# A change to a kernel

A Trainium2 kernel in raw Bass for eight cores. Each change is traced through the code before it is run; then its result is given, and at the end why.

## The inputs

From the reference program:

~~~python
D_MODEL = 1024
BATCH = 16
SEQ = 2048
DEPTH = 1
EPS = 1e-6
POOL_WINDOWS = (2, 4, 8, 16)
N_POOL_GROUPS = len(POOL_WINDOWS)
POOL_WIDTH = D_MODEL // 2
POOL_GC = POOL_WIDTH // N_POOL_GROUPS
HEAD_DIM = 64
N_Q_HEADS = (D_MODEL // 2) // HEAD_DIM
N_KV_HEADS = 2
GROUP = N_Q_HEADS // N_KV_HEADS
ATTN_WIDTH = N_Q_HEADS * HEAD_DIM
KV_WIDTH = N_KV_HEADS * HEAD_DIM
WINDOW = 128
BLOCK = 128
NEG_INF = -1e30
ROPE_THETA = 500000.0
ROT_DIM = HEAD_DIM // 4
N_BRANCHES = 2
GATE_WIDTH = N_BRANCHES * D_MODEL
IN_SPLITS = (POOL_WIDTH, POOL_WIDTH + ATTN_WIDTH, POOL_WIDTH + ATTN_WIDTH + KV_WIDTH,
             POOL_WIDTH + ATTN_WIDTH + 2 * KV_WIDTH)
IN_WIDTH = POOL_WIDTH + ATTN_WIDTH + 2 * KV_WIDTH + GATE_WIDTH
D_FF = 4 * D_MODEL
def setup_inputs(seed: int = 0) -> dict:
    key = jax.random.key(seed)
    ks = jax.random.split(key, 16)
    nrm = jax.random.normal
    f32 = jnp.float32
    def gain(k):
        return 1.0 + 0.1 * nrm(k, (DEPTH, D_MODEL), f32)
    return {
        "x": nrm(ks[0], (BATCH, SEQ, D_MODEL), f32),
        "g_mix_pre": gain(ks[1]),
        "w_in": nrm(ks[2], (DEPTH, D_MODEL, IN_WIDTH), f32) * D_MODEL ** -0.5,
        "b_in": 0.02 * nrm(ks[3], (DEPTH, IN_WIDTH), f32),
        "w_pool": nrm(ks[4], (DEPTH, N_POOL_GROUPS, POOL_GC, POOL_GC), f32) * POOL_GC ** -0.5,
        "pool_scale": 1.0 + 0.1 * nrm(ks[5], (DEPTH, POOL_WIDTH), f32),
        "attn_sinks": 0.5 * nrm(ks[6], (DEPTH, N_Q_HEADS), f32),
        "w_branch_pool": nrm(ks[7], (DEPTH, POOL_WIDTH, D_MODEL), f32) * POOL_WIDTH ** -0.5,
        "w_branch_attn": nrm(ks[8], (DEPTH, ATTN_WIDTH, D_MODEL), f32) * ATTN_WIDTH ** -0.5,
        "w_out": nrm(ks[9], (DEPTH, D_MODEL, D_MODEL), f32) * D_MODEL ** -0.5,
        "g_mix_post": gain(ks[10]),
        "g_mlp_pre": gain(ks[11]),
        "w_up": nrm(ks[12], (DEPTH, D_MODEL, D_FF), f32) * D_MODEL ** -0.5,
        "w_down": nrm(ks[13], (DEPTH, D_FF, D_MODEL), f32) * D_FF ** -0.5,
        "g_mlp_post": gain(ks[14]),
    }
~~~

## The kernel

This version passes the check below. Parts that the changes do not touch are left out, as marked.

~~~python
import contextlib
import numpy as np
import concourse.bass as bass
import concourse.mybir as mybir
from concourse.bass_utils import run_bass_kernel_spmd
F32 = mybir.dt.float32
BF16 = mybir.dt.bfloat16
I32 = mybir.dt.int32
AF = mybir.ActivationFunctionType
ALU = mybir.AluOpType
AX = mybir.AxisListType
NCORES = 8
# ... lines 13 to 16 left out
T = 512
NT = TOK_PER_CORE // T
LAST = NT - 1
EPS = 1e-6
ROPE_THETA = 500000.0
MAGIC = 12582912.0
# ... lines 23 to 30 stand in the diff
        self.known = known
        self.seen = {}
        self.value = {}
        self.sem = {}
    def inc(self, sem, *key, by=1):
        self.value[sem] = self.value.get(sem, 0) + by
        self.seen[(sem,) + key] = (sem, self.value[sem])
        return self.sem[sem], by
    def same(self, sem, *key, as_):
        self.seen[(sem,) + key] = self.seen[as_]
    def ge(self, sem, *key):
        name, value = self.known[(sem,) + key] if self.known is not None else ("c_dve", 1)
        return self.sem[name], value
def build_once(known):
    nc = bass.Bass("TRN2", target_bir_lowering=False, dynamic_dma_scratch_size=4096)
    es = contextlib.ExitStack()
    ev = Events(known)
    inc, same, ge = ev.inc, ev.same, ev.ge
# ... lines 49 to 52 left out
    w_u = din("w_u", [128, 8, 512])
    w_mix = din("w_mix", [8, 128, 3072])
    w_pool = din("w_pool", [128, 4, 128])
    w_out = din("w_out", [128, 8, 1024])
    w_up = din("w_up", [32, 128, 1024])
    w_down = din("w_down", [32, 128, 1024])
# ... lines 59 to 69 left out
    s_wup = scratch("s_wup", [32, 128, 1024], BF16)
    s_wdn = scratch("s_wdn", [32, 128, 1024], BF16)
# ... lines 72 to 83 left out
    def sb(name, shape, dt):
        t = at(name, shape, dt, place[0])
        place[0] = (end[0] + 31) // 32 * 32
        return t
    zone_up = place[0]
    wqkv = sb("wqkv", [128, 8, 768], BF16)
    wu = sb("wu", [128, 8, 512], BF16)
    xin = sb("xin", [128, 2, 1024], F32)
    htok = sb("htok", [128, 2, 1024], BF16)
    up = sb("up", [128, 4, 528], F32)
    ptmp = sb("ptmp", [128, 2, 528], F32)
# ... lines 95 to 101 stand in the diff
    vb = sb("vb", [128, 8, 128], BF16)
    place[0] = zone_up + 65536
    zone_mix = place[0]
    wmix = sb("wmix", [128, 8, 3072], BF16)
    zone_dn = zone_mix + 32768
    hT = sb("hT", [128, 3, 8, 512], BF16)
    wout = sb("wout", [128, 8, 1024], BF16)
# ... lines 109 to 131 left out
    maskp_i = sb("maskp_i", [128, 128], I32)
    maskc = sb("maskc", [128, 128], BF16)
    maskp = sb("maskp", [128, 128], BF16)
    wpool = sb("wpool", [128, 4, 128], BF16)
# ... lines 136 to 144 stand in the diff
    tmpc = sb("tmpc", [128, 16], F32)
    wup = at("wup", [128, 32, 8, 128], BF16, zone_up)
# ... lines 147 to 162 left out
    pa = es.enter_context(nc.psum_tensor("pa", [128, 1024], F32))
    pb = es.enter_context(nc.psum_tensor("pb", [128, 1024], F32))
    ps = es.enter_context(nc.psum_tensor("ps", [128, 2, 2, 256], F32))
    pt = es.enter_context(nc.psum_tensor("pt", [128, 512], F32))
    pv = es.enter_context(nc.psum_tensor("pv", [128, 512], F32))
    ps_bank = [ps[:, n, :, :].rearrange("p a b -> p (a b)") for n in range(2)]
    bank = [pa[:, 0:512], pa[:, 512:1024], pb[:, 0:512], pb[:, 512:1024], ps_bank[0], ps_bank[1], pt[:], pv[:]]
    def bank16(h):
        return bank[h].bitcast(BF16).rearrange("p (j n) -> p j n", j=8)
    pt16 = bank16(6)
    ps_alt = pa[:, :].rearrange("p (k g n) -> p k g n", k=2, g=2)
    tmpn = gt[:].rearrange("p a b n -> p a (b n)")
    diffs = (diff_even, diff_odd)
    wpoolf = gt[:, 0, 0, :].rearrange("p (g c) -> p g c", g=4)
# ... lines 177 to 183 stand in the diff
        ev.sem[name] = es.enter_context(nc.semaphore("d_" + name))
    PRE, POST, MLP, FF = range(4)
# ... lines 186 to 198 stand in the diff
        r0 = n * T + b * 128
        return slice(r0, r0 + 128)
    def x_buffer(n, b):
        return xres[:, b % 2, :] if n < 2 and b >= 2 else xin[:, b % 2, :]
    def x_loaded(n, b):
# ... lines 204 to 212 stand in the diff
        return 0 if t < LAST - 1 or (b + LAST - t) % 2 == 0 else 2
    def sync_program(sp):
        def const(out, in_, sem, key=""):
            with nc.allow_non_contiguous_dma(reason="small constant load"):
                sp.dma_start(out=out, in_=in_).then_inc(*inc(sem, key, by=16))
        def load_x(n, b):
            if n == 1 or n == 2 and b < 2:
                sp.wait_ge(*ge("h", n - 1, b))
            elif n >= 2:
                sp.wait_ge(*ge("h", *divmod(n * 4 + b - 2, 4)))
            sp.dma_start(out=x_buffer(n, b), in_=x_d[rows(n, b), :]).then_inc(*inc(x_loaded(n, b), n, b, by=16))
# ... lines 224 to 230 stand in the diff
            if n >= 3 and b == 0:
                sp.wait_ge(*ge("ga_mm", n - 3, 7))
            s = n % 3
            sp.dma_start_transpose(out=hT[:, s, :, b * 128:(b + 1) * 128], in_=h_d[rows(n, b), :]).then_inc(
                *inc("ht%d" % (s * 4 + b), n, b, by=16))
        def load_res(t, b):
            if t > 0 or b >= 2:
                before = divmod(t * 4 + b - 2, 4)
                sp.wait_ge(*ge("xs%d" % (b % 2), *before))
                sp.wait_ge(*ge("h2", *before))
            else:
                sp.wait_ge(*ge("h", 1, 2 + b))
            sp.dma_start(out=xres[:, b % 2, :], in_=x_d[rows(t, b), :]).then_inc(*inc("rl%d" % (b % 2), t, b, by=16))
        def store_x1(t, b):
            sp.wait_ge(*ge("x1", t, b))
            sp.dma_start(out=x1_d[rows(t, b), :], in_=xres[:, b % 2, :]).then_inc(*inc("xs%d" % (b % 2), t, b, by=16))
        def store_h2(t, b):
# ... lines 248 to 258 stand in the diff
            for b in range(4):
                sp.wait_ge(*ge("hs%d" % (b % 2), t, b))
                sp.dma_start_transpose(out=h2T[:, t % 2, :, b * 128:(b + 1) * 128], in_=h2_d[rows(t, b), :]).then_inc(
                    *inc("h2t%d" % ((t % 2) * 4 + b), t, by=16))
        load_x(0, 0)
        const(gpre[:], g_mix_pre.partition_broadcast(128), "c_gpre")
        for b in range(1, 4):
            load_x(0, b)
# ... lines 267 to 269 left out
        const(wpoolf, w_pool, "c_small", "wpool")
# ... lines 271 to 283 stand in the diff
            if t == LAST - 1:
# ... lines 285 to 287 left out
            if t == LAST:
                sp.wait_ge(*ge("pv_mm", LAST, 7))
                sp.wait_ge(*ge("diff", LAST, 3))
# ... lines 291 to 295 left out
            if t >= 1:
# ... lines 297 to 302 stand in the diff
            if t >= 1:
                store_h2(t - 1, 3)
                load_res(t, 1)
            if t == LAST:
                sp.wait_ge(*ge("ba_mm", LAST, 7))
# ... lines 308 to 318 stand in the diff
                if 0 <= t < LAST and b >= 2:
                    store_h2(t, b - 2)
                if t >= 0 and b >= 2:
                    load_res(t, b)
# ... lines 323 to 327 left out
        sp.wait_ge(*ge("mixn", LAST, 3))
        sp.dma_start(out=gpost2[:], in_=g_mlp_post.partition_broadcast(128)).then_inc(*inc("gpost2", by=16))
# ... lines 330 to 344 left out
        for t in range(NT):
# ... lines 346 to 349 left out
            for b in range(4):
                n = t * 4 + b
                sp.wait_ge(*ge("y", t, b))
                sp.dma_start(out=y_d[rows(t, b), :], in_=xb[:, n % 3, :]).then_inc(*inc("ys%d" % (n % 3), n, by=16))
# ... lines 354 to 357 left out
    def tensor_program(pe):
# ... lines 359 to 362 left out
            freed_by[h] = released
# ... lines 364 to 370 stand in the diff
                lhsT = hT[:, n % 3, k, b * 128:(b + 1) * 128]
                pe.matmul(pb[:, 0:512], lhsT=lhsT, rhs=wqkv[:, k, 0:512], start=k == 0, stop=k == 7)
# ... lines 373 to 379 stand in the diff
                m = pe.transpose(bank16(h)[:, k, :], htok[:, b % 2, k * 128:(k + 1) * 128], ident[:])
            m.then_inc(*inc("h_tr", n, b))
        def qk_transposes(n, b):
            take(6, "qkev", n, b, 1)
            pe.wait_ge(*ge("rope", n, b, 3))
            pe.wait_ge(*ge("qkvp", n, b, 2))
            for g in range(5):
                m = pe.transpose(pt16[:, g, :], qkb[:, b % 2, g * 128:(g + 1) * 128], ident[:])
            m.then_inc(*inc("qk_tr", n, b))
        def pool_in(n, c):
# ... lines 390 to 396 stand in the diff
                m = pe.matmul(bank[in_bank(n, c)], lhsT=wu[:, k, c * 128:(c + 1) * 128], rhs=hT[:, n % 3, k, :], start=k == 0, stop=k == 7)
            m.then_inc(*inc("u_mm", n, c))
        def fuse(fo):
            take(0, "fused", fo)
            if fo == 0:
                pe.wait_ge(*ge("c_dve", "wpool"))
            for g in range(4):
                m = pe.matmul(bank[0][:, g * 128:(g + 1) * 128], lhsT=wpool[:, g, :],
                              rhs=wmix[:, fo, 2048 + g * 128:2048 + (g + 1) * 128], start=True, stop=True)
            m.then_inc(*inc("fuse_mm", fo))
        def scores(a, hs):
            tb, h = divmod(hs, 2)
            gb = block(a, hs)
# ... lines 410 to 426 stand in the diff
        def prob_transposes(a, hs):
            take(6, "ptm", a, hs, 1)
            pe.wait_ge(*ge("pn", a, hs))
            for j in range(4):
                m = pe.transpose(pt16[:, j, :], pn[:, j, :], ident[:])
            m.then_inc(*inc("pt_mm", a, hs))
        def values(a, hs):
            h = hs % 2
            gb = block(a, hs)
            take(7, "yat", a, hs)
            pe.wait_ge(*ge("ptm", a, hs, 1))
            parts = ([(ptp, (gb - 1) % 8)] if gb > 0 else []) + [(ptc, gb % 8)]
            for n, (probs, ks) in enumerate(parts):
                for kv in range(2):
                    r0 = kv * 64
# ... lines 442 to 446 left out
        def gate(t, fo, i):
# ... lines 448 to 451 left out
            for k in range(8):
                c0 = (k * 2 + i) * 128
                m = pe.matmul(bank[2 + i], lhsT=wmix[:, fo, c0:c0 + 128], rhs=hT[:, t % 3, k, :], start=k == 0, stop=k == 7)
            m.then_inc(*inc(name + "_mm", t, fo))
        def branch(t, fo, i):
# ... lines 457 to 464 left out
            for c in range(4):
                c0 = 2048 + (i * 4 + c) * 128
# ... lines 467 to 483 left out
        pe.wait_ge(*ge("c_dve", "ident"))
# ... lines 485 to 490 left out
        for t in range(-1, NT):
            a, n = t + 1, t + 2
            for fo in range(8):
# ... lines 494 to 499 left out
                elif fo == 0:
# ... lines 501 to 506 stand in the diff
                if a < NT and fo > 0:
                    prob_transposes(a, fo - 1)
                if t >= 0:
                    gate(t, fo, 1)
                    branch(t, fo, 0)
# ... lines 512 to 519 stand in the diff
                if a < NT and b == 0:
                    prob_transposes(a, 7)
                if n < NT:
                    if t >= 0 and b > 0:
                        qk_transposes(n, b - 1)
# ... lines 525 to 530 left out
        for t in range(NT):
# ... lines 532 to 542 left out
            for b in range(4):
# ... lines 544 to 547 left out
                for j in range(32):
                    if b == 0:
                        pe.wait_ge(*ge("act", t, j))
                    if t == 0 and b == 0 and j % 4 == 0:
                        pe.wait_ge(*ge("wl%d" % (8 + j // 4)))
# ... lines 553 to 556 left out
    def scalar_program(sc):
        def pre_square(n, b):
# ... lines 559 to 570 stand in the diff
                sc.wait_ge(*ge("diff", n - 1, c))
                sc.wait_ge(*ge("halo", n - 1))
            sc.activation(out=up[:, c, 16:528], in_=bank[in_bank(n, c)], func=AF.Identity, bias=bug[:, c:c + 1]).then_inc(*inc("u", n, c))
        def qk_evict(n, b):
            gb = (n % 4) * 4 + b
            sc.wait_ge(*ge("qk_tr", n, b))
# ... lines 577 to 583 stand in the diff
            if fo >= 2:
                sc.wait_ge(*ge("merged", t, fo - 2))
            elif t > 0:
                sc.wait_ge(*ge("x1", t - 1, 2 + fo))
            sc.activation(out=gt[:, fo % 2, i, :], in_=bank[2 + i], func=AF.Tanh, scale=0.5,
                          bias=bug[:, 4 + i * 8 + fo:5 + i * 8 + fo]).then_inc(*inc(name, t, fo))
        def exps(a, hs):
            sc.wait_ge(*ge("nm", a, hs))
# ... lines 592 to 601 stand in the diff
            if a >= 2 and hs == 0:
                sc.wait_ge(*ge("ba_mm", a - 2, 7))
            sc.copy(out=yattn[:, a % 2, 2 * h:2 * h + 2, tb * 128:(tb + 1) * 128],
                    in_=pv[:, h * 256:(h + 1) * 256].rearrange("p (g q) -> p g q", g=2)).then_inc(*inc("yat", a, hs))
        def fuse(fo):
            sc.wait_ge(*ge("fuse_mm", fo))
            sc.copy(out=wmix[:, fo, 2048:2560], in_=bank[0]).then_inc(*inc("fused", fo))
        def post_square(t, b):
            sc.wait_ge(*ge("wo_mm", t, b))
            if b >= 2:
                sc.wait_ge(*ge("x1", t, b - 2))
            two = pa if wo_pair(t, b) == 0 else pb
            sc.activation(out=tmpn[:, b % 2, :], in_=two[:, :], func=AF.Square, scale=1.0 / 32.0,
                          accum_out=stat(POST, t, b, 0)).then_inc(*inc("postsq", t, b))
        def x1_square(t, b):
            sc.wait_ge(*ge("x1", t, b))
            if t > 0 or b >= 2:
                sc.wait_ge(*ge("hs%d" % (b % 2), *divmod(t * 4 + b - 2, 4)))
            sc.activation(out=h2b[:, b % 2, :], in_=xres[:, b % 2, :], func=AF.Square, scale=1.0 / 32.0,
                          accum_out=stat(MLP, t, b, 0)).then_inc(*inc("x1sq", t, b))
        for name, tab in (("sint", sint), ("cost", cost)):
            sc.wait_ge(*ge("c_dve", name))
            sc.activation(out=tab[:], in_=angt, func=AF.Sin).then_inc(*inc("c_act", name))
        for b in range(4):
            pre_square(0, b)
            if b > 0:
                copy_hT(0, b - 1)
        copy_hT(0, 3)
# ... lines 630 to 637 stand in the diff
                if fo == 0 and t > 0:
# ... lines 639 to 650 stand in the diff
                    fuse(fo)
# ... lines 652 to 654 left out
                    gate(t, fo, 1)
# ... lines 656 to 664 stand in the diff
                if 0 <= t < LAST and b > 0:
                    post_square(t, b - 1)
# ... lines 667 to 673 stand in the diff
                    values(a, 7)
                if 0 <= t < LAST and b > 0:
                    x1_square(t, b - 1)
        for t in range(NT):
            for j in range(32):
# ... lines 679 to 687 left out
                sc.activation(out=rl[:, (t * 32 + j) % 3, :], in_=bank[4 + j % 4], func=AF.Relu).then_inc(*inc("relu", t, j))
            for b in range(4):
# ... lines 690 to 695 left out
                sc.activation(out=tmp2[:, b % 2, :], in_=two[:, :], func=AF.Square, scale=1.0 / 32.0,
                              accum_out=stat(FF, t, b, 0)).then_inc(*inc("ffsq", t, b))
    def vector_program(ve):
        step = [0]
        def after(m):
            step[0] += 1
            m.then_inc(*inc("c_dve", step[0]))
            ve.wait_ge(*ge("c_dve", step[0]))
            return ("c_dve", step[0])
        def norm(n, b):
            ve.wait_ge(*ge("rs", PRE, n, b))
            if n == 0 and b == 0:
                ve.wait_ge(*ge("c_gpre", ""))
            ve.scalar_tensor_tensor(out=htok[:, b % 2, :], in0=x_buffer(n, b), scalar=stat(PRE, n, b, 2), in1=gpre[:],
                                    op0=ALU.mult, op1=ALU.mult).then_inc(*inc("h", n, b))
        def qkv(n, b):
            gb = (n % 4) * 4 + b
# ... lines 713 to 717 left out
            ve.tensor_tensor(out=vb[:, gb % 8, :], in0=pb[:, 640:768], in1=bqkv[:, 640:768], op=ALU.add).then_inc(*inc("qkvp", n, b, 0))
            if n > 0 or b >= 2:
                before = divmod(n * 4 + b - 2, 4)
                ve.wait_ge(*ge("rope", *before, 3))
                ve.wait_ge(*ge("qk_tr", *before))
            heads = pb[:, 0:640].rearrange("p (h d) -> p h d", h=10)
            bias = bqkv[:, 0:640].rearrange("p (h d) -> p h d", h=10)
            ve.tensor_tensor(out=qkrot[:, b % 2, :, :], in0=heads[:, :, 0:16], in1=bias[:, :, 0:16],
                             op=ALU.add).then_inc(*inc("qkvp", n, b, 1))
# ... lines 727 to 747 stand in the diff
                ve.wait_ge(*ge("pv_mm", *divmod(a * 8 + hs - 1, 8)))
            ve.tensor_tensor(out=ptp[:], in0=pt16[:, 0:4, :], in1=maskp[:].unsqueeze(1).broadcast_to([128, 4, 128]),
                             op=ALU.mult).then_inc(*inc("ptm", a, hs, 0))
            ve.tensor_tensor(out=ptc[:], in0=pt16[:, 0:4, :], in1=maskc[:].unsqueeze(1).broadcast_to([128, 4, 128]),
# ... lines 752 to 761 stand in the diff
                ve.wait_ge(*ge(mm, t, fo))
                g = gt[:, fo % 2, i, :]
                ve.scalar_tensor_tensor(out=g, in0=g, scalar=1.0, in1=bank[i], op0=ALU.add, op1=ALU.mult).then_inc(*inc("t12", t, fo, i))
        def post_gain(t, b):
            two = pa if wo_pair(t, b) == 0 else pb
            ve.wait_ge(*ge("postsq", t, b))
            if t == 0 and b == 0:
                ve.wait_ge(*ge("c_gains", ""))
            ve.tensor_tensor(out=tmpn[:, b % 2, :], in0=two[:, :], in1=gpost[:], op=ALU.mult).then_inc(*inc("mixn", t, b))
        def residual(t, b):
            ve.wait_ge(*ge("rs", POST, t, b))
            ve.wait_ge(*ge("mixn", t, b))
            ve.wait_ge(*ge("rl%d" % (b % 2), t, b))
            ve.scalar_tensor_tensor(out=xres[:, b % 2, :], in0=tmpn[:, b % 2, :], scalar=stat(POST, t, b, 2), in1=xres[:, b % 2, :],
                                    op0=ALU.mult, op1=ALU.add).then_inc(*inc("x1", t, b))
# ... lines 777 to 780 left out
        def pool_diff(a, gi):
            w = 2 ** (gi + 1)
            cur = ptmp[:, WIN_LAST[gi], :]
            ve.wait_ge(*ge("win", a, gi, gi))
            diffT = diffs[a % 2]
            if a > 1:
                ve.wait_ge(*ge("bp_mm", a - 2, 7))
            m = ve.scalar_tensor_tensor(out=diffT[:, gi, :], in0=cur[:, 16:528], scalar=1.0 / w, in1=up[:, gi, 16:528],
                                        op0=ALU.mult, op1=ALU.subtract)
            if a % 4 != 0:
                m.then_inc(*inc("diff", a, gi))
                return
            m.then_inc(*inc("win_d", a, gi, 0))
            ve.tensor_tensor(out=tmpc[:, 0:15], in0=cur[:, 16:31], in1=invc[:, gi, 0:15], op=ALU.mult).then_inc(*inc("win_d", a, gi, 1))
            ve.wait_ge(*ge("win_d", a, gi, 1))
            ve.tensor_tensor(out=diffT[:, gi, 0:15], in0=tmpc[:, 0:15], in1=up[:, gi, 16:31], op=ALU.subtract).then_inc(*inc("diff", a, gi))
            ve.wait_ge(*ge("diff", a, gi))
        after(ve.memset(negs[:], NEG))
        ve.wait_ge(*ge("c_pool", "ident"))
        same("c_dve", "ident", as_=after(ve.tensor_copy(out=ident[:], in_=identf)))
        ve.wait_ge(*ge("c_pool", "pos"))
        after(ve.tensor_copy(out=posf, in_=posi))
# ... lines 803 to 805 left out
        c1 = 6.28125
# ... lines 807 to 815 left out
            same("c_dve", name, as_=after(ve.tensor_scalar(out=angt, in0=angt, scalar1=3.1415925, scalar2=-3.1415925,
                                                           op0=ALU.min, op1=ALU.max)))
        for b in range(4):
            norm(0, b)
        ve.wait_ge(*ge("c_pool", "mask"))
        after(ve.tensor_copy(out=maskp_i[:], in_=maskf[:, 0, :]))
        after(ve.tensor_copy(out=maskp[:], in_=maskf[:, 1, :]))
        after(ve.tensor_scalar(out=maskc[:], in0=maskp[:], scalar1=-1.0, scalar2=1.0, op0=ALU.mult, op1=ALU.add))
        after(ve.tensor_scalar(out=nsin[:], in0=sint[:], scalar1=-1.0, scalar2=None, op0=ALU.mult))
        ve.wait_ge(*ge("c_pool", "inv"))
        for gi in range(4):
            after(ve.tensor_copy(out=invc[:, gi, :], in_=invi))
        for gi in range(4):
            after(ve.tensor_scalar(out=invc[:, gi, :], in0=invc[:, gi, :], scalar1=float(2 ** (gi + 1)), scalar2=None, op0=ALU.min))
        after(ve.reciprocal(out=invc[:], in_=invc[:]))
# ... lines 831 to 842 stand in the diff
                if t >= 0 and fo > 0:
                    merge(t, fo - 1)
                if a < NT:
# ... lines 846 to 873 stand in the diff
                if n < NT and t >= 0:
# ... lines 875 to 881 left out
        for t in range(NT):
            for j in range(32):
# ... lines 884 to 888 left out
                ve.wait_ge(*ge("relu", t, j))
# ... lines 890 to 892 left out
                ve.tensor_tensor(out=act[:, j, :], in0=r, in1=r, op=ALU.mult).then_inc(*inc("act", t, j))
            for b in range(4):
# ... lines 895 to 898 left out
                ve.scalar_tensor_tensor(out=tmp2[:, b % 2, :], in0=two[:, :], scalar=stat(FF, t, b, 2), in1=gpost2[:],
                                        op0=ALU.mult, op1=ALU.mult).then_inc(*inc("ffn", t, b))
# ... lines 901 to 908 stand in the diff
            po.tensor_scalar(out=stat(kind, t, b, 1), in0=stat(kind, t, b, 0), scalar1=eps, scalar2=None,
                             op0=ALU.add).then_inc(*inc("rs", kind, t, b, "sum"))
            po.wait_ge(*ge("rs", kind, t, b, "sum"))
            po.tensor_tensor(out=stat(kind, t, b, 2), in0=stat(kind, t, b, 1), in1=mhalf[:], op=ALU.pow).then_inc(*inc("rs", kind, t, b))
        def rope(n, b):
            gb = (n % 4) * 4 + b
            q = b % 2
            rot, ra, rb = qkrot[:, q, :, :], ropea[:, q, :, :], ropeb[:, q, :, :]
            po.wait_ge(*ge("qkvp", n, b, 1))
            po.tensor_tensor(out=ra.rearrange("p h (two d) -> p (h two) d", two=2), in0=rot.rearrange("p h (two d) -> p (h two) d", two=2),
                             in1=cost[:, gb, :].unsqueeze(1).broadcast_to([128, 20, 8]), op=ALU.mult).then_inc(*inc("rope", n, b, 0))
            po.tensor_tensor(out=rb[:, :, 0:8], in0=rot[:, :, 8:16], in1=nsin[:, gb, :].unsqueeze(1).broadcast_to([128, 10, 8]),
                             op=ALU.mult).then_inc(*inc("rope", n, b, 1))
            po.tensor_tensor(out=rb[:, :, 8:16], in0=rot[:, :, 0:8], in1=sint[:, gb, :].unsqueeze(1).broadcast_to([128, 10, 8]),
                             op=ALU.mult).then_inc(*inc("rope", n, b, 2))
# ... lines 924 to 928 left out
        def window(a, gi, st):
            src = up[:, gi, :] if st == 0 else ptmp[:, (WIN_FIRST[gi] + st - 1) % 2, :]
            dst = ptmp[:, (WIN_FIRST[gi] + st) % 2, :]
            sh = 2 ** st
            lo = 2 * sh - 1
            if st == 0:
                po.wait_ge(*ge("u", a, gi))
                if gi == 0:
                    po.wait_ge(*(ge("halo", a - 1) if a > 0 else ge("halo", "zero")))
                    if a > 0:
                        po.wait_ge(*ge("diff", a - 1, 3))
            else:
                po.wait_ge(*ge("win", a, gi, st - 1))
            if gi > 0 and st <= 1:
                po.wait_ge(*ge("diff", a, gi - 1))
            po.tensor_tensor(out=dst[:, lo:528], in0=src[:, lo:528], in1=src[:, lo - sh:528 - sh], op=ALU.add).then_inc(
                *inc("win", a, gi, st))
        def halo(a):
            for gi in range(4):
                po.wait_ge(*ge("diff", a, gi))
# ... lines 949 to 952 left out
        def prob_norm(a, hs):
# ... lines 954 to 971 stand in the diff
        po.wait_ge(*ge("c_pool", "onem"))
        po.affine_select(out=identf, in_=identf, pattern=[[-1, 128]], compare_op=ALU.is_equal, fill=0.0, base=0,
                         channel_multiplier=1).then_inc(*inc("c_pool", "ident"))
        po.affine_select(out=maskf[:, 0, :], in_=maskf[:, 0, :], pattern=[[1, 128]], compare_op=ALU.is_gt, fill=0.0, base=0,
                         channel_multiplier=-1).then_inc(*inc("c_pool", "mask0"))
        po.affine_select(out=maskf[:, 1, :], in_=maskf[:, 1, :], pattern=[[-1, 128]], compare_op=ALU.is_gt, fill=0.0, base=0,
                         channel_multiplier=1).then_inc(*inc("c_pool", "mask"))
        po.iota(posi, pattern=[[128, 16]], base=0, channel_multiplier=1).then_inc(*inc("c_pool", "pos"))
        po.iota(invi, pattern=[[1, 16]], base=1, channel_multiplier=0).then_inc(*inc("c_pool", "inv"))
# ... lines 981 to 999 stand in the diff
                if fo == 0 and t > 0:
# ... lines 1001 to 1017 stand in the diff
                merge(t, 7)
            if a < LAST:
                halo(a)
            for b in range(4):
                if t >= 0 and b > 0:
# ... lines 1023 to 1029 stand in the diff
        root(POST, LAST, 3, "postsq", 4.0 * EPS)
        root(MLP, LAST, 3, "x1sq", EPS)
        for t in range(NT):
            for b in range(4):
                root(FF, t, b, "ffsq", EPS)
                po.wait_ge(*ge("ffn", t, b))
                n = t * 4 + b
                po.wait_ge(*ge("xb%d" % (n % 3), t, b))
                po.tensor_tensor(out=xb[:, n % 3, :], in0=xb[:, n % 3, :], in1=tmp2[:, b % 2, :], op=ALU.add).then_inc(*inc("y", t, b))
# ... lines 1039 to 1088 left out
~~~

## The check

Each version is built for the chip and then run in the instruction-level simulator with its race detector on. The run must end, and the outputs must be finite and agree with the reference within bounds. A version can fail by a data race, a semaphore race, a deadlock, NaN or inf, wrong values, a read of memory that it has not written, or a refusal by the build. The simulator fills memory that was never written with NaN and refuses most reads of bytes that still belong to an earlier tile. The race detector takes semaphore waits and drains, with what follows from them, as order. Queue order serves between TensorE's matmuls and transposes, except in the row-tile case below; on another engine it does not order a compute instruction's write after an earlier compute instruction's read, whatever the distance. It also counts as data races, when nothing orders them, two engines on one PSUM bank and 32-partition quadrant, reads included; two matmuls from different row tiles of one tiling mode into one bank and quadrant; and two Pool instructions in which different Q7 cores both read or both write the same 16 partitions, the cores being counted from each operand's start partition. A wait on an engine's compute instruction covers its earlier compute instructions. Most reads of SBUF or PSUM bytes last written under another tensor's name are refused, padding included.

## Change 1, to the kernel above

~~~diff
--- before.py
+++ after.py
@@ -23,8 +23,8 @@
 NEG = -1e30
 ENGINE_EVENTS = (
     "qkv_mm", "u_mm", "gp_mm", "ga_mm", "bp_mm", "ba_mm", "s_mm", "pt_mm", "pv_mm", "qk_tr", "fuse_mm", "wo_mm", "up_mm", "dn_mm", "h_tr",
-    "presq", "hTc", "u", "qkev", "gp", "ga", "ex", "es", "yat", "fused", "postsq", "x1sq", "relu", "ffsq", "c_act",
-    "h", "qkvp", "cp", "mx", "nm", "nms", "ptm", "den", "rec", "t12", "mixn", "x1", "h2", "diff", "win_d", "act", "ffn", "c_dve",
+    "presq", "hTc", "u", "qkev", "gp", "ga", "ex", "yat", "fused", "postsq", "x1sq", "relu", "ffsq", "c_act",
+    "h", "qkvp", "cp", "sk", "mx", "nm", "ptm", "rec", "t12", "mixn", "x1", "h2", "diff", "win_d", "act", "ffn", "c_dve",
     "rs", "win", "halo", "pn", "merged", "rope", "y", "c_pool")
 class Events:
     def __init__(self, known):
@@ -95,7 +95,7 @@
     diff_even = sb("diff_even", [128, 4, 512], BF16)
     qT = sb("qT", [128, 4, 4, 128], BF16)
     kT = sb("kT", [128, 16 * 128], BF16)
-    prob = sb("prob", [128, 4, 128], F32)
+    prob = sb("prob", [128, 4, 132], F32)
     pn = sb("pn", [128, 4, 128], BF16)
     ptc = sb("ptc", [128, 4, 128], BF16)
     ptp = sb("ptp", [128, 4, 128], BF16)
@@ -136,9 +136,8 @@
     bug = sb("bug", [128, 20], F32)
     pscale = sb("pscale", [128, 4], F32)
     sink8 = sb("sink8", [128, 8], F32)
-    nsink8 = sb("nsink8", [128, 8], F32)
     stats = sb("stats", [128, 128], F32)
-    att = sb("att", [128, 2, 7, 4], F32)
+    att = sb("att", [128, 2, 4, 4], F32)
     invc = sb("invc", [128, 4, 16], F32)
     negs = sb("negs", [128, 1], F32)
     mhalf = sb("mhalf", [128, 1], F32)
@@ -177,7 +176,7 @@
     for name in ENGINE_EVENTS:
         ev.sem[name] = es.enter_context(nc.semaphore(name))
     dma_events = ["c_gpre", "c_qkv", "c_small", "c_gains", "w_qkv", "w_u", "w_out", "gpost2"]
-    dma_events += ["w_mix%d" % f for f in range(8)] + ["cast%d" % c for c in range(16)] + ["wl%d" % c for c in range(16)]
+    dma_events += ["w_mix%d" % f for f in range(8)] + ["cast%d" % c for c in range(32)] + ["wl%d" % c for c in range(16)]
     dma_events += ["xl0", "xl1", "xl2", "xl3", "hst0", "hst1", "rl0", "rl1", "xs0", "xs1", "hs0", "hs1", "xb0", "xb1", "xb2", "ys0", "ys1", "ys2"]
     dma_events += ["ht%d" % n for n in range(12)] + ["h2t%d" % n for n in range(8)]
     for name in dma_events:
@@ -186,13 +185,11 @@
     def stat(kind, t, b, n):
         c = ((kind * 2 + t % 2) * 4 + b) * 4 + n
         return stats[:, c:c + 1]
-    MX, NM, NMS, SUM, ES, DEN, REC = range(7)
+    MX, NM, SUM, REC = range(4)
     def small(hs, n):
         return att[:, hs % 2, n, :]
     def of_half(t8, h):
         return t8.rearrange("p (kv h g) -> p h kv g", kv=2, h=2)[:, h, :, :]
-    def four(ap):
-        return ap.rearrange("p (kv g) -> p kv g", kv=2)
     def block(a, hs):
         return (a % 4) * 4 + hs // 2
     def rows(n, b):
@@ -204,9 +201,14 @@
         return "xl%d" % (b if n < 2 else b % 2)
     def score_bank(a, hs):
         return 0 if a == 0 and hs % 2 == 1 else 4
-    def score_parts(a, hs):
-        s = ps_alt if score_bank(a, hs) == 0 else ps
-        return [s[:, :, :, c:c + 128].rearrange("p a b n -> p (a b) n") for c in (0, 128)]
+    def scores_of(a, hs):
+        return ps_alt if score_bank(a, hs) == 0 else ps
+    def score_part(a, hs, c0, c1):
+        return scores_of(a, hs)[:, :, :, c0:c1].rearrange("p a b n -> p (a b) n")
+    def key_columns(gb):
+        return slice((15 - gb) * 128, (16 - gb) * 128)
+    def h_bank(n, b):
+        return 4 + b if n == 0 else 2
     def in_bank(n, c):
         return c % 2 if n == 0 else 4 + c % 2
     def wo_pair(t, b):
@@ -224,7 +226,7 @@
         def norm_out(n, b):
             sp.wait_ge(*ge("h", n, b))
             sp.dma_start(out=h_d[rows(n, b), :], in_=htok[:, b % 2, :]).then_inc(*inc("hst%d" % (b % 2), n, b, by=16))
-            if n > 1 and n * 4 + b + 2 < NT * 4:
+            if n * 4 + b + 2 < NT * 4:
                 load_x(*divmod(n * 4 + b + 2, 4))
         def norm_back(n, b):
             sp.wait_ge(*ge("hst%d" % (b % 2), n, b))
@@ -248,11 +250,13 @@
             sp.wait_ge(*ge("h2", t, b))
             sp.dma_start(out=h2_d[rows(t, b), :], in_=h2b[:, b % 2, :]).then_inc(*inc("hs%d" % (b % 2), t, b, by=16))
         def load_up(c):
-            sp.wait_ge(*ge("cast%d" % c))
+            for half in range(2):
+                sp.wait_ge(*ge("cast%d" % (2 * c + half)))
             sp.dma_start(out=wup[:, 4 * c:4 * c + 4, :, :].rearrange("p j k n -> p j (k n)"),
                          in_=s_wup[4 * c:4 * c + 4].rearrange("j p n -> p j n")).then_inc(*inc("wl%d" % c, by=16))
         def load_dn(c):
-            sp.wait_ge(*ge("cast%d" % (8 + c)))
+            for half in range(2):
+                sp.wait_ge(*ge("cast%d" % (16 + 2 * c + half)))
             sp.dma_start(out=wdn[:, 4 * c:4 * c + 4, :],
                          in_=s_wdn[4 * c:4 * c + 4].rearrange("j p n -> p j n")).then_inc(*inc("wl%d" % (8 + c), by=16))
         def load_h2T(t):
@@ -271,13 +275,10 @@
         const(sink8[:], attn_sinks.partition_broadcast(128), "c_small")
         for b in range(4):
             load_x(1, b)
-        for b in range(4):
-            norm_out(1, b)
-            if b < 2:
-                load_x(2, b)
-            else:
-                load_res(0, b - 2)
-            norm_back(1, b)
+        for b in range(2):
+            load_x(2, b)
+        for b in range(2):
+            load_res(0, b)
         const(gpost[:], g_mix_post.partition_broadcast(128), "c_gains", "post")
         const(gpre2[:], g_mlp_pre.partition_broadcast(128), "c_gains")
         for t in range(-1, NT):
@@ -297,6 +298,10 @@
                 store_x1(t - 1, 3)
                 store_h2(t - 1, 2)
                 load_res(t, 0)
+            if t == 0:
+                for b in range(3):
+                    norm_out(2, b)
+                    norm_back(2, b)
             if 0 <= t and t + 2 < NT:
                 norm_out(t + 2, 3)
                 norm_back(t + 2, 3)
@@ -308,11 +313,11 @@
                 for c in range(5):
                     load_dn(c)
             for b in range(1, 4):
-                if t + 3 < NT:
+                if 0 <= t and t + 3 < NT:
                     norm_out(t + 3, b - 1)
                 if t >= 0:
                     store_x1(t, b - 1)
-                if t + 3 < NT:
+                if 0 <= t and t + 3 < NT:
                     norm_back(t + 3, b - 1)
                 if t == LAST:
                     store_h2(t, b - 1)
@@ -364,7 +369,7 @@
         def qkv(n, b):
             take(2, "qkvp", n, b, 2)
             take(3, "qkvp", n, b, 2)
-            pe.wait_ge(*(ge("hTc", n, b) if n == 0 else ge("ht%d" % (n % 3 * 4 + b), n, b)))
+            pe.wait_ge(*(ge("hTc", n, b) if n < 2 else ge("ht%d" % (n % 3 * 4 + b), n, b)))
             if n == 0 and b == 0:
                 pe.wait_ge(*ge("w_qkv"))
             for k in range(8):
@@ -373,7 +378,7 @@
                 m = pe.matmul(pb[:, 512:768], lhsT=lhsT, rhs=wqkv[:, k, 512:768], start=k == 0, stop=k == 7)
             m.then_inc(*inc("qkv_mm", n, b))
         def h_transposes(n, b):
-            h = 4 + b
+            h = h_bank(n, b)
             take(h, "hTc", n, b)
             pe.wait_ge(*ge("h", n, b))
             for k in range(8):
@@ -390,7 +395,7 @@
             take(in_bank(n, c), "u", n, c)
             if c == 0:
                 for b in range(1, 4):
-                    pe.wait_ge(*(ge("hTc", n, b) if n == 0 else ge("ht%d" % (n % 3 * 4 + b), n, b)))
+                    pe.wait_ge(*(ge("hTc", n, b) if n < 2 else ge("ht%d" % (n % 3 * 4 + b), n, b)))
                 if n == 0:
                     pe.wait_ge(*ge("w_u"))
             for k in range(8):
@@ -410,17 +415,17 @@
             f = score_bank(a, hs)
             take(f, "ex", a, hs, 3)
             take(f + 1, "ex", a, hs, 3)
-            s = ps_alt if f == 0 else ps
+            s = scores_of(a, hs)
             pe.wait_ge(*ge("qkev", a, tb, 1))
             for g2 in range(2):
                 for kv in range(2):
                     r0 = kv * 64
                     lhsT = qT[r0:r0 + 64, tb, 2 * h + g2, :]
                     if gb > 0:
-                        m = pe.matmul(s[:, kv, g2, :], lhsT=lhsT, rhs=kT[r0:r0 + 64, (gb - 1) * 128:(gb + 1) * 128],
+                        m = pe.matmul(s[:, kv, g2, :], lhsT=lhsT, rhs=kT[r0:r0 + 64, (15 - gb) * 128:(17 - gb) * 128],
                                       start=True, stop=True, tile_position=(r0, 0))
                     else:
-                        m = pe.matmul(s[:, kv, g2, 128:256], lhsT=lhsT, rhs=kT[r0:r0 + 64, 0:128],
+                        m = pe.matmul(s[:, kv, g2, 0:128], lhsT=lhsT, rhs=kT[r0:r0 + 64, key_columns(0)],
                                       start=True, stop=True, tile_position=(r0, 0))
                     if g2 == 1:
                         m.then_inc(*inc("s_mm", a, hs, kv))
@@ -501,6 +506,8 @@
                     for c in range(4):
                         pool_in(0, c)
                 if t < 0 and fo % 2 == 0:
+                    h_transposes(1, fo // 2)
+                elif t < 0:
                     qkv(1, fo // 2)
                 if a < NT and fo == 0:
                     qk_transposes(a, 3)
@@ -512,8 +519,8 @@
                     branch(t, fo, 1)
                 if a < NT and fo > 0:
                     values(a, fo - 1)
-                if t < 0 and fo in (1, 3, 5):
-                    qk_transposes(1, fo // 2)
+                if t < 0 and fo in (2, 4, 6):
+                    qk_transposes(1, fo // 2 - 1)
             for b in range(4):
                 if n < NT and t >= 0:
                     qkv(n, b)
@@ -559,12 +566,12 @@
             sc.wait_ge(*ge(x_loaded(n, b), n, b))
             if n > 0 or b >= 2:
                 before = divmod(n * 4 + b - 2, 4)
-                sc.wait_ge(*(ge("h_tr", *before) if before[0] < 1 else ge("hst%d" % (b % 2), *before)))
+                sc.wait_ge(*(ge("h_tr", *before) if before[0] < 2 else ge("hst%d" % (b % 2), *before)))
             sc.activation(out=htok[:, b % 2, :], in_=x_buffer(n, b), func=AF.Square, scale=1.0 / 32.0,
                           accum_out=stat(PRE, n, b, 0)).then_inc(*inc("presq", n, b))
         def copy_hT(n, b):
             sc.wait_ge(*ge("h_tr", n, b))
-            sc.copy(out=hT[:, n, :, b * 128:(b + 1) * 128], in_=bank16(4 + b)).then_inc(*inc("hTc", n, b))
+            sc.copy(out=hT[:, n, :, b * 128:(b + 1) * 128], in_=bank16(h_bank(n, b))).then_inc(*inc("hTc", n, b))
         def pool_in(n, c):
             sc.wait_ge(*ge("u_mm", n, c))
             if n > 0:
@@ -577,7 +584,7 @@
             if n > 0:
                 sc.wait_ge(*ge("s_mm", n - 1, 2 * b + 1, 1))
             sc.copy(out=qT[:, b, :, :], in_=pt16[:, 0:4, :]).then_inc(*inc("qkev", n, b, 0))
-            sc.copy(out=kT[:, gb * 128:(gb + 1) * 128], in_=pt16[:, 4, :]).then_inc(*inc("qkev", n, b, 1))
+            sc.copy(out=kT[:, key_columns(gb)], in_=pt16[:, 4, :]).then_inc(*inc("qkev", n, b, 1))
         def gate(t, fo, i):
             name = ("gp", "ga")[i]
             sc.wait_ge(*ge(name + "_mm", t, fo))
@@ -592,10 +599,8 @@
             if a > 0 or hs > 0:
                 sc.wait_ge(*ge("pn", *divmod(a * 8 + hs - 1, 8)))
             for j in range(4):
-                sc.activation(out=prob[:, j, :], in_=score_parts(a, hs)[1][:, j, :], func=AF.Exp, scale=0.125, bias=small(hs, NM)[:, j:j + 1],
-                              accum_out=small(hs, SUM)[:, j:j + 1]).then_inc(*inc("ex", a, hs, j))
-            sc.wait_ge(*ge("nms", a, hs))
-            sc.activation(out=small(hs, ES), in_=small(hs, NMS), func=AF.Exp).then_inc(*inc("es", a, hs))
+                sc.activation(out=prob[:, j, 0:129], in_=score_part(a, hs, 0, 129)[:, j, :], func=AF.Exp, scale=0.125,
+                              bias=small(hs, NM)[:, j:j + 1], accum_out=small(hs, SUM)[:, j:j + 1]).then_inc(*inc("ex", a, hs, j))
         def values(a, hs):
             tb, h = divmod(hs, 2)
             sc.wait_ge(*ge("pv_mm", a, hs))
@@ -630,8 +635,6 @@
         sc.wait_ge(*ge("c_dve", "consts"))
         for b in range(1, 4):
             qk_evict(0, b - 1)
-        pre_square(1, 0)
-        pre_square(1, 1)
         for t in range(-1, NT):
             a, n = t + 1, t + 2
             for fo in range(8):
@@ -639,12 +642,16 @@
                     post_square(t - 1, 3)
                 if fo == 1 and t > 0:
                     x1_square(t - 1, 3)
+                if t < 0 and fo in (2, 4, 6):
+                    copy_hT(1, fo // 2)
                 if a < NT and fo >= 2:
                     values(a, fo - 2)
                 if 0 < a < NT and fo == 0:
                     qk_evict(a, 3)
                 if t < 0 and fo in EARLY_NORMS:
                     pre_square(*EARLY_NORMS[fo])
+                if t == 0 and fo in SQUARES_2:
+                    pre_square(2, SQUARES_2[fo])
                 if t >= 0:
                     gate(t, fo, 0)
                 if t == 0:
@@ -656,9 +663,10 @@
                 elif fo == 0:
                     for c in range(4):
                         pool_in(0, c)
+                    copy_hT(1, 0)
                     qk_evict(0, 3)
-                elif fo in (1, 3, 5):
-                    qk_evict(1, fo // 2)
+                elif fo in (2, 4, 6):
+                    qk_evict(1, fo // 2 - 1)
             if a < NT:
                 values(a, 6)
             for b in range(4):
@@ -667,7 +675,7 @@
                 if n < NT:
                     if t >= 0 and b > 0:
                         qk_evict(n, b - 1)
-                    if t < NT - 3 and (t >= 0 or b >= 2):
+                    if 0 <= t < NT - 3:
                         pre_square(t + 3, b)
                     pool_in(n, b)
                 if a < NT and b == 0:
@@ -727,21 +735,18 @@
             ve.tensor_tensor(out=qkb[:, b % 2, :].rearrange("p (h d) -> p h d", h=10)[:, :, 16:64], in0=heads[:, :, 16:64],
                              in1=bias[:, :, 16:64], op=ALU.add).then_inc(*inc("qkvp", n, b, 2))
         def score_max(a, hs):
-            h = hs % 2
             ve.wait_ge(*ge("s_mm", a, hs, 0))
             ve.wait_ge(*ge("s_mm", a, hs, 1))
+            ve.tensor_scalar(out=scores_of(a, hs)[:, :, :, 128:129].rearrange("p a b n -> p a (b n)"), in0=of_half(sink8[:], hs % 2),
+                             scalar1=8.0, scalar2=None, op0=ALU.mult).then_inc(*inc("sk", a, hs))
             mask = maskp_i[:].unsqueeze(1).broadcast_to([128, 4, 128])
-            s_prev, s_cur = score_parts(a, hs)
-            data = s_prev if block(a, hs) > 0 else negs[:].unsqueeze(1).broadcast_to([128, 4, 128])
-            ve.copy_predicated(out=s_cur, mask=mask, data=data).then_inc(*inc("cp", a, hs))
+            data = score_part(a, hs, 128, 256) if block(a, hs) > 0 else negs[:].unsqueeze(1).broadcast_to([128, 4, 128])
+            ve.copy_predicated(out=score_part(a, hs, 0, 128), mask=mask, data=data).then_inc(*inc("cp", a, hs))
             ve.wait_ge(*ge("cp", a, hs))
-            ve.tensor_reduce(out=small(hs, MX), in_=s_cur, axis=AX.X, op=ALU.max).then_inc(*inc("mx", a, hs))
+            ve.wait_ge(*ge("sk", a, hs))
+            ve.tensor_reduce(out=small(hs, MX), in_=score_part(a, hs, 0, 129), axis=AX.X, op=ALU.max).then_inc(*inc("mx", a, hs))
             ve.wait_ge(*ge("mx", a, hs))
-            ve.scalar_tensor_tensor(out=four(small(hs, NM)), in0=four(small(hs, MX)), scalar=-0.125, in1=of_half(nsink8[:], h),
-                                    op0=ALU.mult, op1=ALU.min).then_inc(*inc("nm", a, hs))
-            ve.wait_ge(*ge("nm", a, hs))
-            ve.tensor_tensor(out=four(small(hs, NMS)), in0=four(small(hs, NM)), in1=of_half(sink8[:], h),
-                             op=ALU.add).then_inc(*inc("nms", a, hs))
+            ve.tensor_scalar(out=small(hs, NM), in0=small(hs, MX), scalar1=-0.125, scalar2=None, op0=ALU.mult).then_inc(*inc("nm", a, hs))
         def prob_parts(a, hs):
             ve.wait_ge(*ge("pt_mm", a, hs))
             if a > 0 or hs > 0:
@@ -752,10 +757,7 @@
                              op=ALU.mult).then_inc(*inc("ptm", a, hs, 1))
         def denominators(a, hs):
             ve.wait_ge(*ge("ex", a, hs, 3))
-            ve.wait_ge(*ge("es", a, hs))
-            ve.tensor_tensor(out=small(hs, DEN), in0=small(hs, SUM), in1=small(hs, ES), op=ALU.add).then_inc(*inc("den", a, hs))
-            ve.wait_ge(*ge("den", a, hs))
-            ve.reciprocal(out=small(hs, REC), in_=small(hs, DEN)).then_inc(*inc("rec", a, hs))
+            ve.reciprocal(out=small(hs, REC), in_=small(hs, SUM)).then_inc(*inc("rec", a, hs))
         def merge(t, fo):
             for i, (gate, mm) in enumerate((("gp", "bp_mm"), ("ga", "ba_mm"))):
                 ve.wait_ge(*ge(gate, t, fo))
@@ -831,12 +833,9 @@
         ve.wait_ge(*ge("c_small", ""))
         same("c_dve", "wpool", as_=after(ve.tensor_tensor(out=wpool[:], in0=wpoolf, in1=pscale[:].unsqueeze(2).broadcast_to([128, 4, 128]),
                                                           op=ALU.mult)))
-        after(ve.tensor_scalar(out=nsink8[:], in0=sink8[:], scalar1=-1.0, scalar2=None, op0=ALU.mult))
         same("c_dve", "consts", as_=after(ve.tensor_scalar(out=bug[:, 4:20], in0=bug[:, 4:20], scalar1=0.5, scalar2=None, op0=ALU.mult)))
         for b in range(4):
             qkv(0, b)
-        norm(1, 0)
-        norm(1, 1)
         for t in range(-1, NT):
             a, n = t + 1, t + 2
             for fo in range(8):
@@ -846,28 +845,32 @@
                     score_max(a, fo)
                 if fo == 0 and t > 0:
                     post_gain(t - 1, 3)
-                if t < 0 and fo % 2 == 0:
+                if t < 0 and fo % 2 == QKV_1_IN:
                     qkv(1, fo // 2)
+                if t < 0 and fo in EARLY_NORMS:
+                    norm(*EARLY_NORMS[fo])
+                if t < 0 and fo in FIRST_DIFF_AT:
+                    pool_diff(a, FIRST_DIFF_AT[fo])
                 if a < NT and fo > 0:
                     prob_parts(a, fo - 1)
                 if a < NT:
                     denominators(a, fo)
                 if fo == 0 and t > 0:
                     residual(t - 1, 3)
-                if a < NT and fo in DIFF_AT:
+                if 0 < a < NT and fo in DIFF_AT:
                     pool_diff(a, DIFF_AT[fo])
-                if t < 0 and fo in EARLY_NORMS:
-                    norm(*EARLY_NORMS[fo])
                 if fo == 2 and t > 0:
                     mlp_norm(t - 1, 2)
-                if fo == 4 and 0 <= t and t + 2 < NT:
+                if t == 0 and fo in NORMS_2:
+                    norm(2, NORMS_2[fo])
+                if fo == 4 and 0 < t and t + 2 < NT:
                     norm(t + 2, 3)
                 if fo == 5 and t > 0:
                     mlp_norm(t - 1, 3)
             if t >= 0:
                 merge(t, 7)
             for b in range(4):
-                if t < NT - 3 and (t >= 0 and b >= 1 or b == 3):
+                if 0 <= t < NT - 3 and b >= 1:
                     norm(t + 3, b - 1)
                 if 0 <= t < LAST and b > 0:
                     post_gain(t, b - 1)
@@ -901,8 +904,12 @@
     WIN_FIRST = (0, 1, 1, 0)
     WIN_LAST = (0, 0, 1, 1)
     WIN_AT = {0: ((0, 0),), 1: ((1, 0), (1, 1)), 2: ((2, 0), (2, 1)), 3: ((2, 2),), 4: ((3, 0), (3, 1)), 5: ((3, 2),), 6: ((3, 3),)}
-    EARLY_NORMS = {0: (1, 2), 2: (1, 3), 5: (2, 0), 7: (2, 1)}
+    EARLY_NORMS = {0: (1, 0), 1: (1, 1), 3: (1, 2), 5: (1, 3)}
     DIFF_AT = {0: 0, 1: 1, 3: 2, 6: 3}
+    QKV_1_IN = 1
+    FIRST_DIFF_AT = {1: 0, 2: 1, 4: 2, 7: 3}
+    SQUARES_2 = {0: 0, 1: 1, 3: 2, 4: 3}
+    NORMS_2 = {1: 0, 2: 1, 4: 2, 5: 3}
     def pool_program(po):
         def root(kind, t, b, sq, eps):
             po.wait_ge(*ge(sq, t, b))
@@ -954,18 +961,21 @@
             po.wait_ge(*ge("rec", a, hs))
             if a > 0 or hs > 0:
                 po.wait_ge(*ge("pt_mm", *divmod(a * 8 + hs - 1, 8)))
-            po.tensor_tensor(out=pn[:], in0=prob[:], in1=small(hs, REC).unsqueeze(2).broadcast_to([128, 4, 128]),
+            po.tensor_tensor(out=pn[:], in0=prob[:, :, 0:128], in1=small(hs, REC).unsqueeze(2).broadcast_to([128, 4, 128]),
                              op=ALU.mult).then_inc(*inc("pn", a, hs))
         def merge(t, fo):
             po.wait_ge(*ge("t12", t, fo, 1))
             if t > 0 and fo == 0:
                 po.wait_ge(*ge("wo_mm", t - 1, 3))
             po.tensor_tensor(out=merged[:, fo, :], in0=gt[:, fo % 2, 0, :], in1=gt[:, fo % 2, 1, :], op=ALU.add).then_inc(*inc("merged", t, fo))
+        def cast_mix(f):
+            po.dma_start(out=wmix[:, f, :], in_=w_mix[f]).then_inc(*inc("w_mix%d" % f, by=16))
         def cast_mlp(c):
-            src, dst = (w_up, s_wup) if c < 8 else (w_down, s_wdn)
-            c0 = (c % 8) * 4
-            po.dma_start(out=dst[c0:c0 + 4], in_=src[c0:c0 + 4]).then_inc(*inc("cast%d" % c, by=16))
+            src, dst = (w_up, s_wup) if c < 16 else (w_down, s_wdn)
+            c0 = (c % 16) * 2
+            po.dma_start(out=dst[c0:c0 + 2], in_=src[c0:c0 + 2]).then_inc(*inc("cast%d" % c, by=16))
         po.dma_start(out=wqkv[:], in_=w_qkv).then_inc(*inc("w_qkv", by=16))
+        po.dma_start(out=wu[:], in_=w_u).then_inc(*inc("w_u", by=16))
         po.memset(mhalf[:], -0.5).then_inc(*inc("c_pool", "mhalf"))
         po.memset(identf, 1.0).then_inc(*inc("c_pool", "one"))
         po.memset(maskf, 1.0).then_inc(*inc("c_pool", "onem"))
@@ -981,19 +991,10 @@
         po.memset(up[:, :, 0:16], 0.0).then_inc(*inc("halo", "zero"))
         for b in range(4):
             root(PRE, 0, b, "presq", EPS)
-            if b == 2:
-                po.dma_start(out=wu[:], in_=w_u).then_inc(*inc("w_u", by=16))
-        for f in range(4):
-            po.dma_start(out=wmix[:, f, :], in_=w_mix[f]).then_inc(*inc("w_mix%d" % f, by=16))
-        for f in range(4, 8):
-            po.dma_start(out=wmix[:, f, :], in_=w_mix[f]).then_inc(*inc("w_mix%d" % f, by=16))
-        po.dma_start(out=wout[:], in_=w_out).then_inc(*inc("w_out", by=16))
         po.wait_ge(*ge("c_dve", "consts"))
         po.wait_ge(*ge("c_act", "cost"))
         for b in range(4):
             rope(0, b)
-        root(PRE, 1, 0, "presq", EPS)
-        root(PRE, 1, 1, "presq", EPS)
         for t in range(-1, NT):
             a, n = t + 1, t + 2
             for fo in range(8):
@@ -1001,17 +1002,28 @@
                     root(POST, t - 1, 3, "postsq", 4.0 * EPS)
                 if t >= 0 and fo > 0:
                     merge(t, fo - 1)
-                if a < NT:
+                if 0 < a < NT:
                     for gi, st in WIN_AT.get(fo, ()):
                         window(a, gi, st)
                 if t < 0 and fo in EARLY_NORMS:
                     root(PRE, *EARLY_NORMS[fo], "presq", EPS)
-                if t < 0 and fo % 2 == 0:
+                if t == 0 and fo in SQUARES_2:
+                    root(PRE, 2, SQUARES_2[fo], "presq", EPS)
+                if t < 0 and fo % 2 == QKV_1_IN:
                     rope(1, fo // 2)
                 if a < NT:
                     prob_norm(a, fo)
-                if 0 <= t < 4 and 2 <= fo < 6:
-                    cast_mlp(4 * t + fo - 2)
+                if t < 0:
+                    for gi, st in WIN_AT.get(fo, ()):
+                        window(a, gi, st)
+                if t < 0 and fo % 2 == 0:
+                    cast_mix(fo // 2)
+                if t == 0 and fo < 4:
+                    cast_mix(4 + fo)
+                if t == 0 and fo == 5:
+                    po.dma_start(out=wout[:], in_=w_out).then_inc(*inc("w_out", by=16))
+                if 1 <= t and 1 <= fo < 7 and 6 * (t - 1) + fo - 1 < 32:
+                    cast_mlp(6 * (t - 1) + fo - 1)
                 if fo == 1 and t > 0:
                     root(MLP, t - 1, 3, "x1sq", EPS)
             if t >= 0:
@@ -1023,7 +1035,7 @@
                     root(POST, t, b - 1, "postsq", 4.0 * EPS)
                 if n < NT and t >= 0:
                     rope(n, b)
-                if t < NT - 3 and (t >= 0 or b >= 2):
+                if 0 <= t < NT - 3:
                     root(PRE, t + 3, b, "presq", EPS)
                 if t >= 0 and b > 0:
                     root(MLP, t, b - 1, "x1sq", EPS)
~~~

### Trace

**Step 1. Hunks in order.**
- Events: "es", "nms" and "den" go, "sk" comes.
- `prob` becomes [128,4,132]. `nsink8` goes and `att` shrinks to 4 rows. Casts become 32.
- Helpers: `scores_of`, `score_part`, `key_columns` (reversed blocks in `kT`), and `h_bank` (bank 2 for n=1).
- SP: n=1 no longer goes through DRAM. n=2 is stored and transposed back at t=0. `load_up`/`load_dn` wait on two casts each.
- PE: `h_transposes(1,·)` at even fo and `qkv(1,·)` at odd fo. Scores use reversed keys, with block 0 at columns 0:128.
- ACT: `copy_hT(1,·)`. Exp runs over 129 columns.
- DVE: `score_max` writes a sink column in PSUM. Denominators take the reciprocal directly. Norms and diffs move.
- Pool: windows for a=0 move after `prob_norm`. `cast_mix`, `wout` and the MLP casts are respread.

**Step 2. Semaphores and space.** Engine events number about 50. DMA events are 8+8+32+16+18+20 = 102. The sum is below the 256 on the core, of which some are reserved. `prob` grows 64 bytes per partition, while `nsink8` (32) and three `att` rows (2·3·16 = 96) go, so the named sizes fall.

**Step 3. Key order.** Block gb sits at columns (15-gb)·128. For gb=5, rhs is columns 1280:1536, so block 5 lands in score columns 0:128 and block 4 in 128:256. For gb=0 only columns 0:128 are written. `qk_evict` writes `kT[:, key_columns(gb)]` and "qkev" guards the read. The values path reads `vb` by gb % 8 and is independent of this order.

**Step 4. Does the sink column destroy a needed score?** The sink goes into column 128, which is previous key 0. `mask0` keeps 1.0 where j - p > 0, so for j=0 the mask is 0 on every partition. Previous key 0 is never selected, so its value is not needed. With `scalar1=8.0` and Exp scale 0.125 the sink comes back unscaled, NM = -0.125·max covers it, and SUM includes it. The arithmetic agrees with the removed ES and DEN.

**Step 5. Operand legality of "sk".** The output is fp32 PSUM, [128,2,2] with strides 512 and 256. The input is `of_half(sink8[:], hs % 2)`, [128,2,2] in SBUF. A VectorE fp32 write to PSUM is allowed, and one SBUF tensor is the sole tensor input. Grouping `(b n)` with n=1 leaves step 256, an ordinary free step. For block 0, column 128 is written by this instruction before the 129-column reduce, which waits on "sk", so no unwritten PSUM is read there.

**Step 6. Is "sk" ordered with its neighbours?** The sequence on VectorE is:
`ve.tensor_scalar(out=scores_of(a, hs)[:, :, :, 128:129]...).then_inc(*inc("sk", a, hs))`
then `data = score_part(a, hs, 128, 256) if block(a, hs) > 0 else negs...`
then `ve.copy_predicated(out=score_part(a, hs, 0, 128), mask=mask, data=data)`
then `ve.wait_ge(*ge("cp", a, hs))` and `ve.wait_ge(*ge("sk", a, hs))`.

At a=0, hs=0 and 1, block = 0, so data is `negs`. The copy touches columns 0:128 only and there is no overlap.
At a=0, hs=2, block = 0+1 = 1. Bank f is 4, so scores are in `ps`. Data is columns 128:256, whose first column is 128, the one "sk" has just written in all four (kv, g) groups. The copy reads 128:256 as an operand; the mask only decides what is stored.

Is there a wait between the write and the read? Both "s_mm" waits precede the write, and the "sk" wait comes after the copy. `mask = ...` is Python only, and no drain stands between. The Trainium skill's VectorE page says that the pipeline drain does not make a same-engine read after write safe, and that AWS's compiler treats one as needing a semaphore. The check counts only waits and drains as order outside TensorE. So the column-128 read is unordered with the column-128 write. It recurs at every later hs, a middle trip (a=3, hs=4: block 14) and the last (a=LAST, hs=7) alike.

The value does not matter, since the mask is 0 at j=0, but the conflict is judged by bytes accessed. The reduce, by contrast, does wait on both.

**Step 7. Does anything stop the run before a=0, hs=2?** At t=-1, fo=0:
- ACT squares (1,0), Pool takes its root, and DVE norms it after `score_max(0,0)`.
- PE transposes into bank 2 once `qkvp(0,3,2)` has released it.
- ACT copies after `pool_in(0,·)`.

At fo=1:
- PE `qkv(1,0)` waits `hTc(1,0)`, made at ACT fo=0.
- DVE `qkv(1,0)` follows, then `norm(1,1)`.
- `pool_diff(0,0)` waits win(0,0,0), issued at Pool fo=0.
- Pool's window(1,0) waits diff(0,0), issued before `denominators(0,1)`; `prob_norm(0,1)`, ahead of it in Pool's queue, delays it but closes no cycle.

At fo=2, PE `h_transposes(1,1)` needs h(1,1), from DVE fo=1. No cycle appears. Lines placing `exps` and `scores` are left out; their positions are not guessed.

**Step 8. Later diffs and windows.** The a=0 diffs are at fo 1, 2, 4, 7 and their last windows at fo 0, 1, 3, 6. Each window precedes its diff by one trip. Window(2,0) at fo=2 waits diff(0,1), which DVE issues ahead of `denominators(0,2)`. Window(3,0) at fo=4 likewise follows diff(0,2).

**Step 9. n=2 and xin.** `load_x(2,0)` waits h(1,0). `load_x(2,2)` is issued in `norm_out(2,0)` after h(2,0), and ACT squares (2,2) at t=0, fo=3, after hst(2,0). `pre_square(2,0)` waits h_tr(1,2), since before[0]=1 < 2; that covers PE's read of `htok[:,0]`. `load_res(0,0)` waits h(1,2), the last reader of `xres[:,0]`. These close.

**Step 10. Casts.** Index 6(t-1)+fo-1 reaches 31 at t=6, fo=2. With NT=8 (16·2048/8/512) that is LAST-1. `load_up(c)` waits casts 2c and 2c+1, and `load_dn(c)` waits 16+2c and 17+2c, so all 32 are named. No fault is seen.

**Step 11. Weighing.** One fault stands: the VectorE write of score column 128 followed at once by a copy whose data operand includes that column, with the "sk" wait one instruction too late. It exists on every schedule from a=0, hs=2 on, in the first phase. No earlier deadlock or refusal shows in the printed lines. The values would probably agree, because the mask never picks that column, so the race detector should be what stops this version: a data race in PSUM.

Verdict before the run: it fails with a data race (chance of passing: 9 in 100).

### Result

The version failed with a data race.

~~~text
RaceCondition: Single-core race (core 0)
READ(ps) without proper synchronization with prior op WRITE(ps) which is DVE instruction #75, but this READ is only synchronized with DVE instructions through #73.
Prior Instruction I-12902 : DVE TensorScalarPtr out=[dt.float32@ps_set+128:[[1024, 128], [256, 4]]] in=[dt.float32@sink8_84_set:[[8, 128], [4, 2], [1, 2]], 8] op0=AluOpType.mult reverse0=False op1=AluOpType.bypass reverse1=False apply_transpose=False is_tensor_scalar_addr=False is_scalar_tensor_tensor=False is_tensor_tensor_scan=False negate_second_output=False  update:S[sk]++1
Current Instruction I-12903 : DVE CopyPredicated out=[dt.float32@ps_set:[[1024, 128], [256, 4], [1, 128]]] in=[dt.int32@maskp_i_78_set:[[128, 128], [0, 4], [1, 128]], dt.float32@ps_set+128:[[1024, 128], [256, 4], [1, 128]]]  update:S[cp]++1
~~~

## Trying a fix

Step 6 found this fault. I-12902, DVE #75, is the "sk" write at ps+128; I-12903, the `copy_predicated`, reads ps+128 for 128 columns, synchronized only through #73. The "sk" wait must stand before the copy; there it serves the reduce too.

~~~diff
--- before.py
+++ after.py
@@ -742,7 +742,7 @@
             mask = maskp_i[:].unsqueeze(1).broadcast_to([128, 4, 128])
             data = score_part(a, hs, 128, 256) if block(a, hs) > 0 else negs[:].unsqueeze(1).broadcast_to([128, 4, 128])
+            ve.wait_ge(*ge("sk", a, hs))
             ve.copy_predicated(out=score_part(a, hs, 0, 128), mask=mask, data=data).then_inc(*inc("cp", a, hs))
             ve.wait_ge(*ge("cp", a, hs))
-            ve.wait_ge(*ge("sk", a, hs))
             ve.tensor_reduce(out=small(hs, MX), in_=score_part(a, hs, 0, 129), axis=AX.X, op=ALU.max).then_inc(*inc("mx", a, hs))
             ve.wait_ge(*ge("mx", a, hs))
~~~

The copy now starts after the sink write has completed, for `ps` and `ps_alt` alike, and the reduce still follows both writes. The awaited instruction is earlier in the same queue, so no cycle arises; counts and space stay unchanged. The remaining risk is a fault hidden behind this early stop, likely in the moved casts, whose buffers may share bytes with setup constants in left-out lines, or in the n=2 schedule. Chance of passing: 77 in 100.

The patched version passed the check.

The pass confirms the "sk" fault and that the moved wait cures it, but it does not prove the other hunks one by one; the patched version was not run on a chip. Order is added for block 0 too, where `negs` is the data and nothing overlaps. With the sink write kept ahead of the copy, and the copy still reading column 128, a wait or an explicit drain must stand between them; another cure is to put the sink write after the copy, behind a "cp" wait. The forecast's risk rested partly on left-out lines and did not show.

## Why change 1 failed

The deciding rule is the check's: outside TensorE, waits and drains make order. Before the change, matmuls alone wrote the score columns that the copy takes as data, and the two "s_mm" waits ordered that read.

By the mask of step 4 a chip would probably have kept its values: whichever value the copy read at column 128, it would not store it (not run).

The trace in hindsight. The forecast before the run was right, and step 6 decided it. One phrase there is false: "It recurs at every later hs". By `(a % 4) * 4 + hs // 2`, a=4 with hs 0 and 1 gives block 0 again, so `negs` is the data and nothing overlaps; the step's block 14 for a=3, hs=4 is right. Step 7 rests partly on the left-out body of `take` and on unseen places of `exps` and `scores`, as it half admits; step 10 infers NT=8, since the line that sets TOK_PER_CORE is left out. The first result settles that the run reached the DVE pair without an earlier failure. The pass of the patched version leaves no second fault standing in this check.

To carry over. When a new write goes into a tile, compare its bytes with the full access pattern of each later reader, including elements a mask discards, and find the waits or drains that order each overlapping read after the write.
